# A change to a kernel

A Trainium2 kernel in Tile. Each change is traced through the code before it is run; then its result is given, and at the end why.

## The inputs

From the reference program:

~~~python
D_MODEL = 1024
BATCH = 1
SEQ = 256
DEPTH = 1
DN_HEADS = 8
DN_HEAD_DIM = 64
DN_WIDTH = DN_HEADS * DN_HEAD_DIM
DN_CONV = 3
DN_CHUNK = 64
ATT_GROUPS = ((128, 1), (512, 4), (2048, 16))
N_GROUPS = 3
ATT_HEADS_PER_GROUP = 8
ATT_HEAD_DIM = 64
ATT_HEADS = N_GROUPS * ATT_HEADS_PER_GROUP
ATT_WIDTH = ATT_HEADS * ATT_HEAD_DIM
ATT_OUT_WIDTH = ATT_HEADS_PER_GROUP * ATT_HEAD_DIM
ATT_BLOCK = 64
ALIBI_MAX = 8.0
D_FF = 2816
FFN_CONV = 3
IN_PROJ_SIZES = (3 * DN_WIDTH, DN_WIDTH, 2 * DN_HEADS, 2 * DN_HEADS,
                 ATT_WIDTH, ATT_WIDTH, ATT_WIDTH, D_MODEL, D_MODEL)
D_IN_PROJ = 3 * DN_WIDTH + DN_WIDTH + 4 * DN_HEADS + 3 * ATT_WIDTH + 2 * D_MODEL
EPS = 1e-6
NEG_INF = -1e30
DEPTH_2 = 2
CHUNK = 64
Q_BLOCK = 128
NORM_EPS = 1e-6
DA_HEADS = 4
DA_DK = 64
DA_DV = 2 * DA_DK
HG_HEADS = 4
HG_DK = 128
HG_DV = 128
ML_HEADS = 4
ML_DK = 128
ML_DV = 128
ML_CONV = 4
N_BRANCH = 3
BRANCH_W = 512
N_EXPERTS = 8
TOP_K = 2
N_DENSE = (DEPTH_2 + 1) // 2
def setup_inputs(seed=0):
    out = dict(first_inputs(seed))
    for name, value in second_inputs(seed + 1).items():
        if name != "x":
            out[name + "_2"] = value
    return out
def setup_inputs(seed=0):
    import zlib
    import numpy as np
    out = dict(_drawn_inputs(seed))
    spreads = {}
    factors = {'attn_q_norm_w': 5.659,
     'attn_k_norm_w': 5.367,
     'norm1_w_2': 7.156,
     'norm2_w_2': 4.037,
     'c_conv_b_2': 200.0,
     'a_qnorm_w_2': 8.0,
     'a_knorm_w_2': 8.0,
     'a_lambda_q2_2': 6.724,
     'a_lambda_k2_2': 3.206,
     'a_subln_w_2': 44.078,
     'b_lb_logits_2': 5.346,
     'b_gnorm_w_2': 8.0,
     'c_igate_b_2': 64.0,
     'c_norm_w_2': 46.805,
     'moe_router_b_2': 20.791,
     'c_conv_w_2': 2.682,
     'a_lambda_q1_2': 8.0,
     'a_lambda_k1_2': 7.286}
    for name, (base, spread) in spreads.items():
        noise = np.random.default_rng([zlib.crc32(name.encode()), seed]).standard_normal(out[name].shape)
        drawn = base * np.exp(spread * noise) if base else spread * noise
        out[name] = __import__('jax').numpy.asarray(drawn.astype(out[name].dtype))
    for name, factor in factors.items():
        out[name] = (out[name] * factor).astype(out[name].dtype)
    return out
~~~

## The kernel

This version passes the check below. Parts that the changes do not touch are left out, as marked.

~~~python
import math
from contextlib import ExitStack
from itertools import chain
import numpy as np
import concourse.bass as bass
import concourse.tile as tile
from concourse import mybir
import concourse._compat as _compat
def _quiet(msg, *args, **kwargs):
    pass
_compat.warn_once_per_call_stack = _quiet
_compat.log.warn_once_per_call_stack = _quiet
F = mybir.dt.float32
R = mybir.dt.float32r
BF = mybir.dt.bfloat16
I32 = mybir.dt.int32
U8 = mybir.dt.uint8
AF = mybir.ActivationFunctionType
OP = mybir.AluOpType
AX = mybir.AxisListType
PSUM = bass.MemoryType.PSUM
DRAM = bass.MemoryType.DRAM
S, D, DFF = 256, 1024, 2816
LINE = 32
MOVING = ("wh", "wl", "xTH", "xTL", "cond")
NE = 8
GATHER = 3, 4, 5, 6, 7
SCATTER = 0, 1
LOADS, SPLITS = 18, 5
LEAD = 6
P5 = 2
FILLM = (0, 0, 1, 1)
FILLH = (8, 7)
FILLD = ()
FILLA = ((0,), (1, 2), (3,), (4,))
MORDER = (0, 1, 2, 3)
HORDER = (1, 2, 0)
GT0 = ("g", "a")
GT1 = ("g", "g", "h")
GT2 = ("g",)
GT3 = ("h", "g")
GT4 = ("g",)
STEPS = (5,) * 11
WAIT1 = 3
WAIT2 = 2
PT2 = "m"
PT4 = "m"
P0 = (6, 0)
P1 = (4, None)
# ... lines 50 to 56 stand in the diff
MOD_ROWS = (0, 8, 32, 16, 24, 64)
EPS = 1e-6
BIG = 1e30
MAGIC = float(0x5F3759DF)
W = 2048
DIL = (1, 4, 16)
RAD = (64, 64, 64)
SLOPE = [2.0 ** (-8.0 * k / 24.0) for k in range(1, 25)]
def _ut(w, c0, n=256):
    return w[:, c0:c0 + n].reshape(8, 128, n).transpose(1, 0, 2).reshape(128, 8 * n)
def _un(w, k0, c0, kc=4, n=512):
    return w[k0:k0 + 128 * kc, c0:c0 + n].reshape(kc, 128, n).transpose(1, 0, 2).reshape(128, kc * n)
def _block1_units(i):
    w, u = i["w_in"][0], []
    u += [_ut(w, 256 * j) for j in range(6)]
    u += [_un(w, 512 * h, 1536) for h in range(2)]
    for c in (2, 3, 0, 1):
        u += [_un(w, 512 * h, 6688 + 512 * c) for h in range(2)]
    u += [_un(i["w_attn_out"][0], 0, 512 * c) for c in range(2)]
    u += [_un(i["w_dn_out"][0], 0, 512 * c) for c in range(2)]
    for c in range(2):
        u += [_un(i["w_o"][0], 512 * h, 512 * c) for h in range(2)]
    up, dn = i["w_ffn_up"][0], i["w_ffn_down"][0]
    for j in range(11):
        u += [_ut(up, 256 * j), _ut(up, DFF + 256 * j), _un(dn, 256 * j, 0, 2, 1024)]
    return u
def _attention_units(i):
    w, u = i["w_in"][0], []
    for b in range(4):
        for s in range(3):
            c = np.concatenate([w[:, 2080 + 1536 * s + 512 * g + 128 * b:][:, :128] for g in range(3)], axis=1)
            u += [_un(c, 512 * h, 0, 4, 384) for h in range(2)]
    return u
def _mixer_units(i, l):
# ... lines 91 to 97 left out
    for b in (2, 1, 0):
        for c in range(2):
            u += [_un(w, 512 * h, 5640 + 1024 * b + 512 * c) for h in range(2)]
            u.append(_un(i["w_branch_2"][l, b], 0, 512 * c))
# ... lines 102 to 113 left out
def _moe_units(i, e):
# ... lines 115 to 121 left out
    u.append(_un(w2, 2560, 0, 2, 1024))
    return u
def _vec_columns(i):
# ... lines 125 to 127 left out
    col = lambda a, n: a.reshape(n, 128).T
    two = lambda a: np.concatenate([a, a]).reshape(128, 1)
# ... lines 130 to 138 left out
    for l in range(2):
# ... lines 140 to 153 left out
        for k, r in enumerate(MOD_ROWS):
            bm[r:r + 8] = i["b_mod_2"][l].reshape(6, 8, 128)[k]
        put(f"bm{l}", bm)
    row = lambda a: np.broadcast_to(a.reshape(1, -1), (128, a.size))
# ... lines 158 to 162 left out
def _constants():
# ... lines 164 to 166 left out
    c["ident"] = p == f
    same = p // 64 == f // 64
# ... lines 169 to 194 left out
        both = np.concatenate([2 * np.arange(128), 2 * np.arange(128) + 1])[None, :]
# ... lines 196 to 210 left out
def _level_masks():
# ... lines 212 to 214 left out
    for b in (1, 2, 4, 8, 16, 32, 64):
        m.append((s // (2 * b) == t // (2 * b)) & (s // b % 2 == 0) & (t // b % 2 == 1))
# ... lines 217 to 219 left out
    o, at = {}, 0
# ... lines 221 to 224 left out
def pack(i):
    i = {k: np.ascontiguousarray(v) for k, v in i.items()}
    v = _vec_columns(i)
    a = {
# ... lines 229 to 236 left out
        "lam": np.stack([np.concatenate([np.broadcast_to(i[f"a_lambda_{n}_2"][l][None], (128, 64))
                                         for n in ("q1", "k1", "q2", "k2")], axis=1) for l in range(2)]),
# ... lines 239 to 248 left out
def sooner(n):
    def wrap(f):
        def traced(self, *args, **kw):
            with self.tc.high_priority(offset=n):
# ... lines 253 to 255 left out
class Prog:
    def __init__(self, tc, es, A, out, voff, dbg=None):
# ... lines 258 to 262 left out
        self.pools = {
            "sb": pool("sb", bufs=1),
            "mv": pool("mv", bufs=1, side="right"),
            "dr": pool("dr", bufs=1, space=DRAM),
            "pg": pool("pg", bufs=3, space=PSUM),
        }
        self.keep = {"wr": 4, "wh": 3, "wl": 3, "x": 2, "xTH": 1, "xTL": 1, "ty": 22, "vecs": 1, "ident": 1,
                     "identb": 1, "msc": 4, "modT": 2, "cond": 1, "one": 1, "iota": 1}
        self.raw_ring = self.pair_ring = None
        self.bufs, self.csts, self.mk, self.raws, self.ready = {}, {}, {}, {}, {}
# ... lines 273 to 275 left out
    def phase(self, name, ps, bufs):
        self.bufs, self.psb = bufs, ps
# ... lines 278 to 280 left out
        self.pools["ph"] = es.enter_context(self.tc.tile_pool(name=name, bufs=1))
        self.pools["ps"] = es.enter_context(self.tc.tile_pool(name=name + "ps", bufs=1, space=PSUM))
        return es
    def t(self, tag, shape, dt=F, name=None, bufs=None):
        self.n += 1
        if tag in self.keep:
            pool, b = self.pools["mv" if tag in MOVING else "sb"], self.keep[tag]
        else:
            pool, b = self.pools["ph"], self.bufs.get(tag, bufs or 1)
        return pool.tile(list(shape), dt, tag=tag, name=name or f"{tag}_{self.n}", bufs=b)
    def line(self, tag, n, dt=F):
        return self.t(tag, [128, -(-n // LINE) * LINE], dt)[:, :n]
    def p(self, tag, shape):
        self.n += 1
        if tag == "g":
            return self.pools["pg"].tile(list(shape), F, tag=tag, name=f"{tag}_{self.n}", bufs=3)
        return self.pools["ps"].tile(list(shape), F, tag=tag, name=f"{tag}_{self.n}", bufs=self.psb[tag])
# ... lines 298 to 307 left out
    def masks(self, *names):
        for n in names:
            o, w = self.coff[n]
            f = self.t("s1", [128, w])
# ... lines 312 to 327 left out
        for _ in range(3):
# ... lines 329 to 336 left out
    def load(self, arr, idx, j, width=W):
        w, n = width // 2, self.keep["wr"]
        if self.raw_ring:
            raw = self.raw_ring[self.nr % len(self.raw_ring)]
        else:
            own = self.nr < LEAD or (self.nr - LEAD) % (n + self.bufs.get("xr", 0)) < n
            raw = self.t("wr" if own else "xr", [128, w])
# ... lines 344 to 383 left out
        mm = self.nc.tensor.matmul
        mm(ps, lh, rh, start=first, stop=False)
        mm(ps, lh, rl, start=False, stop=False)
        mm(ps, ll, rh, start=False, stop=last)
# ... lines 388 to 390 left out
    def gemm_n(self, units, xh, xl, n, ps=None, first=True, last=True, toks=(0, 1), apart=False):
# ... lines 392 to 396 left out
        blocks = [range(b, b + kc) for b in range(0, len(ks), kc)] if not apart else [range(len(ks))]
# ... lines 398 to 412 left out
    def rows(self, pairs, xh, xl):
        out = [[] for _ in pairs]
        for t in range(2):
            for us, o in zip(pairs, out):
                ps = self.p(self.gtag(), [128, 512])
                for i, u in enumerate(us):
                    ks = [(h[:, k], l[:, k]) for h, l, kc in u for k in range(kc)]
                    for k, (h, l) in enumerate(ks):
                        self.three(ps[:, i * 256:i * 256 + 256], xh[:, t, k], xl[:, t, k], h, l, k == 0, k == 7)
                o.append(self.t("s2", [128, 512]))
                self.nc.scalar.activation(o[t], ps, AF.Copy)
        return out
    def columns(self, rows):
        out = [self.p("m", [128, 2, 256]) for _ in range(2)]
        for i, o in enumerate(out):
            for t in range(2):
                for b in range(2):
                    self.nc.tensor.transpose(o[:, b, t * 128:t * 128 + 128], rows[t][:, (2 * i + b) * 128:][:, :128],
                                             self.ident)
        return out
    def small(self, arr, n, xh, xl, idx=None):
        nc, w = self.nc, self.t("sw", [128, 8, n])
        h, l = self.t("swh", [128, 8, n], R), self.t("swl", [128, 8, n], R)
        src = self.A[arr] if idx is None else self.A[arr][idx]
        nc.sync.dma_start(w.rearrange("p k n -> p (k n)"), src)
# ... lines 438 to 443 left out
    def split_act(self, src, hi, lo, scale=None):
        nc = self.nc
        if scale is None:
            nc.scalar.activation(hi, src, AF.Copy)
            nc.vector.tensor_tensor(lo, src, hi.bitcast(F), OP.subtract)
        else:
            nc.scalar.activation(hi, src, AF.Copy, scale=scale)
            nc.vector.scalar_tensor_tensor(lo, src, scale, hi.bitcast(F), OP.mult, OP.subtract)
    @sooner(30)
    def to_t(self, nat, nb, scale, tag="s4", ptag="m"):
        nc = self.nc
        hi, lo = (self.xh, self.xl) if nb == 8 else (self.t(tag, [128, 2, nb, 128], R) for _ in range(2))
        for t in range(2):
            for b in range(0, nb, 4):
                ps = self.p(ptag, [128, 4, 128])
                for j in range(4):
                    nc.tensor.transpose(ps[:, j], nat[t][:, (b + j) * 128:(b + j + 1) * 128], self.ident)
                self.split_act(ps, hi[:, t, b:b + 4], lo[:, t, b:b + 4], scale)
        return hi, lo
    def norm_row(self, i):
        w, src = self.t("s4", [128, 1024]), self.A["nr"][i]
        self.nc.sync.dma_start(w, bass.AP(tensor=src.tensor, offset=src.offset, ap=[[0, 128], [1, 1024]]))
# ... lines 466 to 469 left out
    def norm_rows(self, t, scale, pin):
        nc, x, r = self.nc, self.x[t], self.inverse_rms(t)
        xn = self.t("s4", [128, 1024])
        for b in range(0, 8, 4):
            bs = slice(b * 128, b * 128 + 512)
            if scale is not None:
                last = nc.vector.scalar_tensor_tensor(xn[:, bs], x[:, bs], r, scale[:, bs], OP.mult, OP.mult)
# ... lines 477 to 482 left out
    def norm_turn(self, t, xn, scale, shift, ptag):
        nc = self.nc
        for b in range(0, 8, 4):
            ps = self.p(ptag, [128, 4, 128])
            for j in range(4):
                nc.tensor.transpose(ps[:, j], xn[:, (b + j) * 128:(b + j + 1) * 128], self.ident)
# ... lines 489 to 492 left out
    def modulated(self, ps, b, scale, shift, hi, lo):
        nc, v = self.nc, self.t("s2", [128, 4, 128])
# ... lines 495 to 501 left out
    def squares(self, t, c):
        ss, sq = self.t("ty", [128, 1]), self.t("s2", [128, 512], BF)
# ... lines 504 to 511 left out
    def head_norm(self, xs, nh, dh, outs, mul, add, scale=None, tag="s2"):
        nc, n = self.nc, len(xs)
        hv = lambda a: a.rearrange("p (h d) -> p h d", h=nh)
        ss = self.t("ty", [128, n, nh])
        for i, x in enumerate(xs):
            sq = self.t(tag, [128, nh, dh])
            nc.scalar.activation(sq, hv(x), AF.Square)
            nc.vector.tensor_reduce(ss[:, i], sq, AX.X, OP.add)
        r = self.rsqrt(ss, mul, add)
        for i, x in enumerate(xs):
            if scale and scale[i]:
                nc.vector.tensor_scalar(r[:, i], r[:, i], scale[i], None, OP.mult)
            nc.vector.tensor_tensor(hv(outs[i]), hv(x), r[:, i, :, None].to_broadcast([128, nh, dh]), OP.mult)
# ... lines 525 to 527 left out
    def setup(self):
# ... lines 529 to 533 left out
        self.constants("ident")
        self.vecs = self.t("vecs", [128, -(-self.nvec // LINE) * LINE])
        self.ident = self.csts["ident"]
        self.ident_b = self.t("identb", [128, 128], BF)
        self.one = self.t("one", [128, 32])
        nc.vector.memset(self.one, 1.0)
    @sooner(300)
    def conv3(self, ps, wname, blk0, out):
        nc = self.nc
        w = self.vec(wname)
        for b in range(2):
            j = 3 * (blk0 + b)
            nc.scalar.activation(out[:, b], ps[:, b], AF.Copy, scale=w[:, j + 1:j + 2])
# ... lines 547 to 550 left out
    def silu2(self, x, out, shape, tag="s2"):
# ... lines 552 to 555 left out
    def delta_in(self):
        nc = self.nc
        pn = {}
        self.qkv = {}
        for u in range(6):
# ... lines 561 to 564 left out
            c, s = self.t("s2", [128, 2, 256]), self.t("s2", [128, 2, 256])
# ... lines 566 to 568 left out
            for t in range(2):
                if u % 2 == 0:
                    pn[a, t] = self.p("m", [128, 512])
                for b in range(2):
                    c0 = (2 * (u % 2) + b) * 128
                    nc.tensor.transpose(pn[a, t][:, c0:c0 + 128], s[:, b, t * 128:t * 128 + 128], self.ident)
            if u % 2 == 1:
                for t in range(2):
                    o = self.qkv[a, t] = self.t("s2", [128, 512])
                    nc.scalar.activation(o, pn[a, t], AF.Copy, scale=0.5 if a == 2 else 1.0)
            if u == 4:
                qk = [self.qkv[a, t] for a in range(2) for t in range(2)]
                self.head_norm(qk, 8, 64, qk, 1.0, 4.0 * EPS, (0.125, 0.125, None, None))
        ps = self.small("wab", 32, self.xh, self.xl)
        ab = self.t("s1", [128, 256])
        nc.scalar.activation(ab[0:32], ps[0:32], AF.Copy)
        pt = self.p("m", [128, 2, 32])
        for t in range(2):
            nc.tensor.transpose(pt[:, t], ab[0:32, t * 128:t * 128 + 128], self.ident[0:32, 0:32])
        self.ab = self.t("ab", [128, 2, 32])
        nc.vector.tensor_copy(self.ab, pt)
    def delta(self):
        nc, mm = self.nc, self.nc.tensor.matmul
        y, m, e, l = (self.t("ty", [128, 2, 16]) for _ in range(4))
        nc.vector.tensor_tensor(y, self.ab[:, :, 0:16], self.vec("dtb")[:, None, :].to_broadcast([128, 2, 16]), OP.add)
# ... lines 594 to 601 left out
        nc.vector.scalar_tensor_tensor(g, m, -1.0, ea[:, None, :].to_broadcast([128, 2, 16]), OP.mult, OP.mult)
        be = self.t("dbe", [128, 2, 16])
        nc.scalar.activation(be, self.ab[:, :, 16:32], AF.Tanh, scale=0.5)
        nc.vector.tensor_scalar(be, be, 0.5, 0.5, OP.mult, OP.add)
# ... lines 606 to 608 left out
        for j, n in enumerate(("blk", "hA0", "hA1")):
            mm(pg[:, 32 + 32 * j:64 + 32 * j], self.cst(n), g, start=True, stop=True)
        G = self.t("dG", [128, 128])
        nc.vector.tensor_copy(G, pg)
        Gn = G[:, 0:32].rearrange("p (d t h) -> p d t h", d=2, t=2)
        eG, ek, bE = (self.t(n, [128, 2, 2, 8]) for n in ("deG", "dek", "dbE"))
        nc.scalar.activation(eG, Gn, AF.Exp)
        nc.vector.tensor_tensor(ek, G[:, 32:64].rearrange("p (t d h) -> p d t h", t=2, d=2), Gn, OP.subtract)
        nc.scalar.activation(ek, ek, AF.Exp)
        nc.vector.tensor_tensor(bE, be.rearrange("p t (d h) -> p d t h", d=2), eG, OP.mult)
        dec = self.t("ddec", [128, 8, 4])
        for par in range(2):
            ls = slice(64 * par, 64 * par + 64)
            src = G[ls, 64:128].rearrange("p (a h q) -> p a h q", a=8, q=2)[:, :, :, par]
            nc.scalar.activation(dec[ls], src, AF.Exp)
        kq = [self.t("s4", [128, 4, 2, 128]) for _ in range(2)]
        for t in range(2):
            for j, a in enumerate((1, 0)):
                pt = self.p("m", [128, 4, 128])
                for b in range(4):
                    nc.tensor.transpose(pt[:, b], self.qkv[a, t][:, b * 128:b * 128 + 128], self.ident)
                nc.scalar.activation(kq[t][:, :, j], pt, AF.Copy)
        AQ = {}
        Ad = self.pools["dr"].tile([128, 1024], F, name="inv_in")
        Yd = self.pools["dr"].tile([128, 1024], F, name="inv_out")
        for t in range(2):
            E = []
            br = []
            for d in range(2):
                gs = slice(8 * d, 8 * d + 8)
                rhs, rb = self.t("s2", [128, 8, 64]), self.t("s2", [128, 8, 64])
                tri = self.cst("tcf" if d == 0 else "tcb")
                nc.vector.tensor_tensor(rhs, g[:, t, gs][:, :, None].to_broadcast([128, 8, 64]),
                                        tri[:, None, :].to_broadcast([128, 8, 64]), OP.mult)
                nc.vector.tensor_tensor(rb, be[:, t, gs][:, :, None].to_broadcast([128, 8, 64]),
                                        self.cst("dlt")[:, None, :].to_broadcast([128, 8, 64]), OP.mult)
                pe = self.p("m", [128, 8, 64])
                mm(pe, self.cst("blk"), rhs, start=True, stop=False)
                mm(pe, self.ident_b, self.mk["mkf" if d == 0 else "mkb"][:, None, :].to_broadcast([128, 8, 64]),
                   start=False, stop=True)
                ee = self.t("s2", [128, 8, 64])
                nc.vector.tensor_tensor(ee, pe, Gn[:, d, t][:, :, None].to_broadcast([128, 8, 64]), OP.subtract)
                nc.scalar.activation(ee, ee, AF.Exp)
                E.append(ee)
                pb = self.p("m", [128, 8, 64])
                mm(pb, self.cst("blk"), rb, start=True, stop=True)
                AQ[t, d] = self.t("s4", [128, 8, 2, 64])
                br.append(pb)
            for par in range(2):
                ls = slice(64 * par, 64 * par + 64)
                pk = self.p("m", [128, 4, 2, 64])
                for b in range(4):
                    for a in range(2):
                        cs = slice(a * 64, a * 64 + 64)
                        mm(pk[64 * a:64 * a + 64, b], kq[t][ls, b, 0, cs], kq[t][ls, b, :, cs], start=True, stop=True)
                for d in range(2):
                    ev = E[d].rearrange("p (b q) i -> p b q i", q=2)[:, :, par]
                    nc.vector.tensor_tensor(
                        AQ[t, d].rearrange("p (b q) s i -> p b q s i", q=2)[:, :, par], pk,
                        ev[:, :, None, :].to_broadcast([128, 4, 2, 64]), OP.mult)
            for d in range(2):
                a_ = AQ[t, d][:, :, 0, :]
                nc.vector.tensor_tensor(a_, a_, br[d], OP.mult)
                if d == 0:
                    src = a_
                else:
                    src = self.t("s2", [128, 8, 64])
                    tmp = self.t("s2", [128, 8, 64])
                    nc.gpsimd.tensor_copy(tmp, a_)
                    nc.vector.transpose(src, tmp)
                for r in range(4):
                    c0 = 32 * (r % 2)
                    dst = bass.AP(tensor=Ad.tensor, offset=Ad.offset + (d * 64 + t * 4 + r) * 1024,
                                  ap=[[32, 32], [8 * 1024, 8], [1, 32]])
                    nc.sync.dma_start(dst, src[32 * r:32 * r + 32, :, c0:c0 + 32])
        U = self.t("s4", [128, 1024])
        nc.sync.dma_start(U, Ad)
        Y = self.t("s4", [128, 1024])
        pr = self.t("s4", [128, 1024])
        nc.gpsimd.memset(Y, 0.0)
        nc.gpsimd.memset(bass.AP(tensor=Y.tensor, offset=Y.offset, ap=[Y.ap[0], [33, 32]]), 1.0)
        av = lambda tl, off, dims: bass.AP(tensor=tl.tensor, offset=tl.offset + off, ap=[tl.ap[0]] + dims)
        for i in range(31):
            n, m = 31 - i, i + 1
            yv, pv = av(Y, m, [[32, m], [1, n]]), av(pr, 0, [[n, m], [1, n]])
# ... lines 694 to 795 stand in the diff
            else:
                nc.vector.tensor_tensor(self.od[t][P], self.od[t][P], of, OP.add)
            yield
    def delta_out(self, zs):
        nc = self.nc
        on = [self.t("s2", [128, 512]) for _ in range(2)]
        self.head_norm(self.od, 8, 64, on, 1.0 / 64, EPS)
        for t in range(2):
            nc.vector.tensor_tensor(on[t], on[t], zs[t], OP.mult)
        w = self.t("ty", [128, 1])
        nc.vector.tensor_scalar(w, self.vec("dnn"), 0.5, None, OP.mult)
        return self.to_t(on, 4, w)
    def attn_in(self, b):
        nc, out = self.nc, []
        raw = []
        xh, xl = (a.rearrange("p (k n t) -> p t k n", k=8, t=2) for a in self.xT)
        for s in range(3):
            i = 6 * b + 2 * s
            ps = self.gemm_n(self.units("wt", (i, i + 1), 4, 1536), xh, xl, 384)
            v = self.t("at3", [128, 2, 384]) if s == 2 else None
            for t in range(2):
                if s < 2:
                    raw.append(self.t("aq", [128, 384]))
                nc.scalar.activation(raw[-1] if s < 2 else v[:, t], ps[t], AF.Copy)
        self.head_norm(raw, 6, 64, raw, 1.0 / 64, EPS, tag="ap")
        for s in range(2):
            dst = self.t("at3", [128, 3, 256])
            for t in range(2):
                pt = self.p("a", [128, 3, 128])
                for g in range(3):
                    nc.tensor.transpose(pt[:, g], raw[2 * s + t][:, g * 128:g * 128 + 128], self.ident)
                nc.scalar.activation(dst[:, :, t * 128:t * 128 + 128], pt, AF.Copy,
                                     scale=self.awq if s == 0 else self.vec("akn"))
            out.append(dst)
        return *out, v
    def attn(self, fill):
        nc, mm = self.nc, self.nc.tensor.matmul
# ... lines 833 to 836 left out
        on = [self.t("on", [128, 512]) for _ in range(2)]
        def scores(i, qkv):
            qT, kT, _ = qkv
            h, qt = i // 2, i % 2
            L, qs = slice(64 * (h % 2), 64 * (h % 2) + 64), slice(qt * 128, qt * 128 + 128)
            bias, P = self.t("ap", [128, 512]), self.t("ap", [128, 512])
# ... lines 843 to 845 left out
            mm(pa[:, 0:256], qT[L, 0, qs], kT[L, 0, :], start=True, stop=True)
            for g in (1, 2):
                mm(pa[:, 128 + 128 * g:256 + 128 * g], qT[L, g, qs], kT[L, g, qs], start=True, stop=True)
            mx, sm = self.t("ty", [128, 1]), self.t("sm", [128, 1], bufs=4)
            nc.vector.tensor_tensor_reduce(P, pa, bias, 1.0, -3e38, OP.add, OP.max, mx)
            nc.vector.tensor_scalar(mx, mx, -1.0, None, OP.mult)
            nc.scalar.activation(P, P, AF.Exp, bias=mx, accum_out=sm)
            nc.vector.reciprocal(sm, sm)
            return P, sm
        def values(i, qkv, P, sm):
            v = qkv[2]
            h, qt = i // 2, i % 2
            PT = self.t("ap", [128, 512])
            pt = self.p("a", [128, 4, 128])
            for j in range(4):
                nc.tensor.transpose(pt[:, j], P[:, j * 128:j * 128 + 128], self.ident)
            nc.scalar.activation(PT, pt.rearrange("p j q -> p (j q)"), AF.Copy)
            po = self.p("a", [128, 64])
            for j, (t, g) in enumerate(((0, 0), (1, 0), (qt, 1), (qt, 2))):
                c = g * 128 + 64 * (h % 2)
                mm(po, PT[:, j * 128:j * 128 + 128], v[:, t, c:c + 64], start=(j == 0), stop=(j == 3))
            nc.vector.tensor_scalar(on[qt][:, h * 64:h * 64 + 64], po, sm, None, OP.mult)
        prev = None
        for b in range(4):
            qkv = self.attn_in(b)
            for i in range(4 * b, 4 * b + 4):
                cur = (i, qkv, *scores(i, qkv))
# ... lines 873 to 878 left out
        oh, ol = (self.t("s4", [128, 2, 4, 128], R) for _ in range(2))
        for qt in range(2):
            pt = self.p("a", [128, 4, 128])
            for b in range(4):
                nc.tensor.transpose(pt[:, b], on[qt][:, b * 128:b * 128 + 128], self.ident)
            self.split_act(pt.rearrange("p b (t q) -> p t b q", t=2), oh[:, :, :, qt::2], ol[:, :, :, qt::2])
        return oh, ol
    def block1(self):
        with self.phase("mix1", *MIX1):
# ... lines 888 to 890 left out
    def block1_mixer(self):
# ... lines 892 to 897 left out
        self.nc.vector.tensor_copy(self.ident_b, self.ident)
# ... lines 899 to 902 left out
        def gate(i, c):
            u = 8 + 4 * i + 2 * c
            ps = self.gemm_n(self.units("wa", (u, u + 1), 4), self.xh, self.xl, 512)
            for t in range(2):
                tg[i, c, t] = self.t("tg", [128, 512], bufs=8)
                nc.scalar.activation(tg[i, c, t], ps[t], AF.Tanh, scale=0.5)
        def z():
            ps = self.gemm_n(self.units("wa", (6, 7), 4), self.xh, self.xl, 512)
            for t in range(2):
                zs.append(self.t("zs", [128, 512], bufs=2))
                self.silu2(ps[t], zs[t], [128, 512], "ap")
        one = lambda i, c: (lambda: gate(i, c))
# ... lines 915 to 917 left out
        mix = [self.t("s4", [128, 1024]) for _ in range(2)]
# ... lines 919 to 938 left out
    def gated(self, out, tg, ps, first, tag="s2"):
# ... lines 940 to 946 left out
    def block1_ffn(self):
# ... lines 948 to 956 left out
        def up(j):
            pg, pu = self.up_product(lambda j: [self.unit("wa", 24 + 3 * j + i, 8) for i in range(2)], j)
            cg, cu, sg = (self.t("s2", [128, 2, 256]) for _ in range(3))
            self.conv3(pg, "ffc", 2 * j, cg)
            self.conv3(pu, "ffc", 22 + 2 * j, cu)
            nc.scalar.activation(sg, cg, AF.Silu)
            nc.vector.tensor_tensor(sg, sg, cu, OP.mult)
            hh, hl = self.t("s2", [128, 2, 256], R), self.t("s2", [128, 2, 256], R)
# ... lines 965 to 973 left out
    def ffn_loop(self, up, down, mod, gate, then):
        h, last = up(0), []
        for j in range(11):
            nx = up(j + 1) if j < 10 else None
            if j == 0:
                py = [[self.p("m", [128, 512]) for _ in range(2)] for _ in range(2)]
            w = self.unit(*down(j), 2)
            if j < 8:
                self.ffn_down(w, h, py, (0, 1), j == 0, False)
            else:
                last.append((w, h))
# ... lines 985 to 987 left out
        for _ in mod:
# ... lines 989 to 991 left out
        for t in range(2):
            for i in range(3):
                self.ffn_down(*last[i], py, (t,), False, i == 2)
            for c in range(2):
                self.residual(py[t][c], t, c, gate)
            turn.append(then(t))
        for f in turn:
            f()
    def ffn_down(self, u, hs, py, toks, first, last):
        hh, hl = hs
        for k, (h, l, _) in enumerate(u):
            for t in toks:
                ts = slice(t * 128, t * 128 + 128)
                for c in range(2):
                    cs = slice(c * 512, c * 512 + 512)
                    self.three(py[t][c], hh[:, k, ts], hl[:, k, ts], h[:, 0, cs], l[:, 0, cs],
# ... lines 1008 to 1015 left out
    def modulation(self, l, vs):
        nc, mm = self.nc, self.nc.tensor.matmul
# ... lines 1018 to 1024 left out
        def sums(some):
            ps, n = self.p("n", [128, 512]), 64 * len(some)
            for i in range(n // 32):
                mm(ps[32 * i:32 * i + 32], self.one, some[i // 2][1][:, 512 * (i % 2):][:, :512], start=True, stop=True,
                   tile_position=(0, 32 * i))
# ... lines 1030 to 1032 left out
            for i, (v, _) in enumerate(some):
                src = bass.AP(tensor=row.tensor, offset=row.offset + 64 * i * step,
                              ap=[[32 * step, 2], [128, 4], [1, 128]])
                nc.sync.dma_start(M[MOD_ROWS[v]:MOD_ROWS[v] + 8], src)
                if v in (2, 5):
                    todo.append([WAIT2, gate, v])
                elif v == 4:
                    todo.append([WAIT2, columns])
# ... lines 1041 to 1045 left out
        def columns():
            nc.vector.tensor_tensor(M[0:32], M[0:32], bm[0:32], OP.add)
            pt = self.p("n", [128, 32])
            nc.tensor.transpose(pt, M[0:32], self.ident[0:32, 0:32])
            T = self.t("modT", [128, 32], bufs=2)
            nc.vector.tensor_copy(T, pt)
            sc = [self.t("msc", [128, 8], bufs=4) for _ in range(2)]
            for j in range(2):
                nc.vector.scalar_tensor_tensor(sc[j], T[:, 16 * j + 8:16 * j + 16], 1.0, self.vec(f"n{j + 1}{l}"),
                                               OP.add, OP.mult)
            self.mod[l] = (sc[0], T[:, 0:8], sc[1], T[:, 16:24])
        some = []
        for n, v in enumerate(vs):
            acc = self.t("macc", [128, 1024], bufs=4)
            for k in range(8):
                ck = self.cond[:, k:k + 1]
                raw = self.t("rawm", [128, 1024], bufs=3)
                nc.sync.dma_start(raw, self.A["wm"][(l * 3 + v // 2) * 8 + k][:, 1024 * (v % 2):1024 * (v % 2) + 1024])
                if k:
                    i = nc.vector.scalar_tensor_tensor(acc, raw, ck, acc, OP.mult, OP.add)
                else:
                    i = nc.vector.tensor_scalar(acc, raw, ck, None, OP.mult)
                self.after(i, self.pins[1])
                tick()
                yield
            some.append((v, acc))
            if len(some) == 2 or n == len(vs) - 1:
                todo.append([WAIT1, sums, some])
                some = []
        while todo:
            tick()
            yield
    def gate_rows(self, l, j, tag="s4"):
        g, dr = self.t(tag, [128, 1024]), self.gates[l, j]
        self.nc.sync.dma_start(g, bass.AP(tensor=dr.tensor, offset=dr.offset, ap=[[0, 128], [1, 1024]]))
        return g
    @sooner(30)
    def residual(self, ps, t, c, gate, tag="s2"):
        nc = self.nc
        cs = slice(c * 512, c * 512 + 512)
# ... lines 1086 to 1153 left out
    def mlstm(self, l, fill):
        nc, mm = self.nc, self.nc.tensor.matmul
        hn = [self.t("m2", [128, 4, 128]) for _ in range(2)]
        sc = 0.25 * 128 ** -0.5
# ... lines 1158 to 1184 left out
        on = [self.t("tc", [128, 512]) for _ in range(2)]
# ... lines 1186 to 1263 left out
    def hgrn(self, l, fill):
        nc, mm = self.nc, self.nc.tensor.matmul
# ... lines 1266 to 1340 left out
        on = [self.t("h2", [128, 512]) for _ in range(2)]
# ... lines 1342 to 1347 left out
    def diff_in(self, l):
        nc = self.nc
        arr = f"wb{l}"
        self.dT = []
        wq = self.line("dwq", 1)
        nc.vector.tensor_scalar(wq, self.vec(f"qn{l}"), 0.125, None, OP.mult)
        raw = []
# ... lines 1355 to 1360 left out
        for s in range(2):
            dst = self.t("m4", [128, 4, 256])
            for t in range(2):
                pt = self.p("m", [128, 4, 128])
# ... lines 1365 to 1373 left out
    def diff(self, l, fill):
        nc, mm = self.nc, self.nc.tensor.matmul
# ... lines 1376 to 1387 left out
        for t in range(2):
            n, b0 = (128, 0) if t == 0 else (256, 128)
            ts = slice(t * 128, t * 128 + 128)
            P, sm, mx = [], self.t("ty", [128, 4, 2]), self.t("ty", [128, 4, 2])
            for h in range(4):
                L = slice(64 * (h % 2), 64 * (h % 2) + 64)
# ... lines 1394 to 1408 left out
            po = self.p("m", [128, 4, 128])
            for a in range(0, 4, 2):
                pt = self.p("h", [128, 2, 2, 128])
# ... lines 1412 to 1426 left out
        on = [self.t("tc", [128, 512]) for _ in range(2)]
# ... lines 1428 to 1448 left out
        for _ in fill:
# ... lines 1450 to 1453 left out
        for _ in fill:
# ... lines 1455 to 1460 left out
        for _ in chain(fill, self.branch(arr, 2, ya, mix)):
# ... lines 1462 to 1476 left out
    def ffn(self):
        nc = self.nc
        with self.phase("ffn2", *FFN):
# ... lines 1480 to 1487 left out
            def up(j):
                pg, pu = self.up_product(lambda j: [self.unit("wb0", 44 + 3 * j + i, 8) for i in range(2)], j)
# ... lines 1490 to 1498 left out
        nc, mm, x = self.nc, self.nc.tensor.matmul, self.x[t]
# ... lines 1500 to 1508 left out
    def route(self):
# ... lines 1510 to 1522 left out
        bc = lambda a: a.to_broadcast([128, 2, 8])
# ... lines 1524 to 1530 left out
    def weights(self):
        nc = self.nc
        p, m8, o1, o2, _ = self.picks
        mx, sm, dn = (self.t("ty", [128, 2]) for _ in range(3))
        bc = lambda a: a.to_broadcast([128, 2, 8])
# ... lines 1536 to 1548 left out
        nc, mm = self.nc, self.nc.tensor.matmul
# ... lines 1550 to 1555 left out
        nc, mm = self.nc, self.nc.tensor.matmul
# ... lines 1557 to 1562 left out
    def gather(self, e, base):
        nc, mm = self.nc, self.nc.tensor.matmul
        sc, sh = self.mod[1][2:4]
# ... lines 1566 to 1597 left out
        pt = self.p("g2", [128, 260])
# ... lines 1599 to 1607 left out
    def expert_up(self, e, j, g, prev):
        nc, u0, kc = self.nc, 33 * e + 6 * j, 4 if j < 5 else 2
        two = lambda u: self.gemm_n(self.units("we", (u, u + 1), 4), g[0], g[1], 512, toks=(0,))[0]
        h = self.turned(*prev) if prev and j == 5 else None
        p1 = two(u0)
        if prev and j < 5:
            h = self.turned(*prev)
        p3 = two(u0 + 2) if j < 5 else p1[:, 256:512]
# ... lines 1616 to 1619 left out
    def turned(self, e, j, g, hs):
# ... lines 1621 to 1627 left out
    def expert_down(self, e, j, g, hh, hl):
        u0, py = 33 * e + 6 * j, g[4]
# ... lines 1630 to 1633 left out
        else:
            u = self.unit("we", u0 + 2, 2)
            for c in range(2):
                cs = slice(c * 512, c * 512 + 512)
                for k, (h, l, _) in enumerate(u):
                    self.three(py[c], hh[:, 0, k], hl[:, 0, k], h[:, 0, cs], l[:, 0, cs], False, k == 1)
    def scatter(self, g, first, last):
        nc, mm, oT, cw, py = self.nc, self.nc.tensor.matmul, *g[2:]
# ... lines 1642 to 1654 left out
        for c in range(2):
            cs = slice(c * 512, c * 512 + 512)
            ys, yh, yl = ready[c] if last else rows(c)
            self.split_act(ys, yh, yl)
            for t in range(2):
                po = self.p("g" if last else "g2", [128, 512])
# ... lines 1661 to 1670 left out
    def experts(self, base):
        prev, nx, sc = None, list(self.gather(0, base))[-1], iter(())
        if not base:
            self.largest()
        for e in range(NE):
            g = nx
            for j in range(6):
# ... lines 1678 to 1684 left out
                if prev:
                    self.expert_down(*prev[:3], *h)
                    if j == 0:
                        sc = self.scatter(prev[2], e == 1, False)
# ... lines 1689 to 1692 left out
        for _ in self.scatter(prev[2], False, True):
# ... lines 1694 to 1697 left out
    def moe_body(self):
# ... lines 1699 to 1702 left out
        sc, sh = self.mod[1][2:4]
# ... lines 1704 to 1740 left out
def build(nc, shapes, voff, dbg=None, stop=None):
    A = {n: nc.dram_tensor(f"in_{n}_dram", s, d, kind="ExternalInput").ap() for n, (s, d) in shapes.items()}
# ... lines 1743 to 1754 left out
~~~

## The check

Each version is built for the chip and then run in the instruction-level simulator with its race detector on. The run must end, and the outputs must be finite and agree with the reference within bounds. A version can fail by a data race, a semaphore race, a deadlock, NaN or inf, wrong values, a read of memory that it has not written, or a refusal by the build. The simulator fills memory that was never written with NaN and refuses most reads of bytes that still belong to an earlier tile. Tile gives a tile its slot at its first write; tiles of one tag take their slots in the order in which the code first writes them, while other ready work may be reordered; a deadlock over slots is found when the kernel is built.

## Change 1, to the kernel above

~~~diff
--- before.py
+++ after.py
@@ -50,7 +50,7 @@
 P2 = (2, 1)
 P3 = (2, 4)
 P4 = (0, 1)
-MIX1 = {"m": 3, "a": 2}, dict(s4=7, s2=13, s1=2, at3=5, ap=6, aq=4, on=2, dT=4)
+MIX1 = {"m": 3, "a": 2}, dict(s4=8, s2=13, s1=2, at3=5, ap=6, aq=4, on=2, dT=4)
 FFN = {"m": 4, "n": 1}, dict(s4=5, s2=15, xr=4, xh=5, xl=5)
 MIX2 = {"m": 3, "h": 2}, dict(s4=5, hx=2, m4=2, m2=6, h2=5, ti=4, tc=4, y=3, tg=4, hs=2, mix=2, od=2, s1=7)
 MOE = {"m": 4, "g2": 1}, dict(s4=5, s2=8, xr=14, xh=4, xl=4)
@@ -694,102 +694,121 @@
             nc.vector.tensor_tensor(pv, av(U, 32 * i + m, [[0, m], [1, n]]), av(Y, i, [[32, m], [0, n]]), OP.mult)
             nc.vector.tensor_tensor(yv, yv, pv, OP.subtract)
         nc.sync.dma_start(Yd, Y)
-        DT = {}
-        for t in range(2):
+        TT = self.inverses(Yd, AQ)
+        kd, U, kqd = {}, {}, {}
+        for t in range(2):
+            bc = lambda s: s[:, :, None].to_broadcast([128, 8, 64])
+            hv = lambda x: x.rearrange("p (h e) -> p h e", h=8)
+            q, k, v = (hv(self.qkv[a, t]) for a in range(3))
             for d in range(2):
-                dt_ = self.t("dT", [128, 8, 32], bufs=4) if d == 0 else self.t("s1", [128, 8, 32])
-                for r in range(4):
-                    src = bass.AP(tensor=Yd.tensor, offset=Yd.offset + (d * 64 + t * 4 + r) * 1024,
-                                  ap=[[32, 32], [8 * 1024, 8], [1, 32]])
-                    nc.sync.dma_start(dt_[32 * r:32 * r + 32], src)
-                if d == 1:
-                    o = self.t("dT", [128, 8, 32], bufs=4)
-                    nc.vector.transpose(o, dt_)
-                    dt_ = o
-                DT[t, d] = dt_
-        kd, bv, kqd = {}, {}, {}
-        for d in range(2):
-            for t in range(2):
                 kqd[t, d] = self.t("s4" if d else "x", [128, 4, 2, 128])
-                bc = lambda s: s[:, :, None].to_broadcast([128, 8, 64])
-                hv = lambda x: x.rearrange("p (h e) -> p h e", h=8)
-                q, k, v = (hv(self.qkv[a, t]) for a in range(3))
-                kd[t, d], bv[t, d] = (self.t("s2", [128, 8, 64]) for _ in range(2))
+                tq, tk = self.t("s2", [128, 8, 64]), self.t("s2", [128, 8, 64])
+                kd[t, d], U[t, d] = (self.t("s2", [128, 8, 64]) for _ in range(2))
+                nc.vector.tensor_tensor(tq, q, bc(eG[:, d, t]), OP.mult)
+                tf = tq.rearrange("p h e -> p (h e)")
+                pt = self.p("m", [128, 4, 128])
+                for b in range(4):
+                    nc.tensor.transpose(pt[:, b], tf[:, b * 128:b * 128 + 128], self.ident)
+                nc.scalar.activation(kqd[t, d][:, :, 1], pt, AF.Copy)
+                nc.vector.tensor_tensor(U[t, d], v, bc(be[:, t, 8 * d:8 * d + 8]), OP.mult)
+                nc.vector.tensor_tensor(tk, k, bc(bE[:, d, t]), OP.mult)
                 nc.gpsimd.tensor_tensor(kd[t, d], k, bc(ek[:, d, t]), OP.mult)
-                nc.gpsimd.tensor_tensor(bv[t, d], v, bc(be[:, t, 8 * d:8 * d + 8]), OP.mult)
-                for j, (src, sc) in enumerate(((k, bE[:, d, t]), (q, eG[:, d, t]))):
-                    tmp = self.t("s2", [128, 8, 64])
-                    nc.vector.tensor_tensor(tmp, src, bc(sc), OP.mult)
-                    tf = tmp.rearrange("p h e -> p (h e)")
-                    pt = self.p("m", [128, 4, 128])
-                    for b in range(4):
-                        nc.tensor.transpose(pt[:, b], tf[:, b * 128:b * 128 + 128], self.ident)
-                    nc.scalar.activation(kqd[t, d][:, :, j], pt, AF.Copy)
+                pu, pw = self.p("m", [128, 8, 64]), self.p("m", [128, 4, 128])
+                for a in range(2):
+                    P, cs = slice(64 * a, 64 * a + 64), slice(64 * a, 64 * a + 64)
+                    for h in range(8):
+                        L = slice(64 * (h % 2), 64 * (h % 2) + 64)
+                        mm(pu[P, h], TT[t, d][P, h], U[t, d][P, h], start=True, stop=True)
+                        mm(pw[L, h // 2, cs], tk[P, h], TT[t, d][P, h], start=True, stop=True)
+                nc.scalar.activation(U[t, d], pu, AF.Copy)
+                nc.scalar.activation(kqd[t, d][:, :, 0], pw, AF.Copy)
         St = []
         for d in range(2):
             s_ = self.t("s2", [128, 4, 2, 64])
             nc.gpsimd.memset(s_, 0.0)
             St.append(s_)
         self.od = [self.t("s2", [128, 512]) for _ in range(2)]
-        chains = [self.delta_chain(d, AQ, DT, bv, kd, kqd, St[d], dec) for d in range(2)]
+        chains = [self.delta_chain(d, AQ, U, kd, kqd, St[d], dec) for d in range(2)]
         for _ in zip(*chains):
             pass
-    def delta_chain(self, d, AQ, DT, bv, kd, kqd, St, dec):
+    def inverses(self, Yd, AQ):
+        nc, mm = self.nc, self.nc.tensor.matmul
+        TT, TP = {}, {}
+        for t in range(2):
+            TP[t] = self.t("s4", [128, 2, 8, 64])
+            nc.gpsimd.memset(TP[t], 0.0)
+        for t in range(2):
+            for d in range(2):
+                T = TT[t, d] = TP[t][:, d]
+                raw, turned = (self.t("dT", [128, 8, 32], bufs=4) for _ in range(2))
+                for r in range(4):
+                    src = bass.AP(tensor=Yd.tensor, offset=Yd.offset + (d * 64 + t * 4 + r) * 1024,
+                                  ap=[[32, 32], [8 * 1024, 8], [1, 32]])
+                    nc.sync.dma_start(raw[32 * r:32 * r + 32], src)
+                nc.vector.transpose(turned, raw)
+                across, plain = (raw, turned) if d == 0 else (turned, raw)
+                for r in range(4):
+                    R4 = slice(32 * r, 32 * r + 32)
+                    nc.scalar.activation(T[R4, :, 32 * (r % 2):32 * (r % 2) + 32], across[R4], AF.Copy)
+                py, px = self.p("m", [128, 8, 32]), self.p("m", [128, 8, 32])
+                y = self.t("s1", [128, 8, 32])
+                b1 = 1 - d
+                blocks = []
+                for a in range(2):
+                    p0 = 64 * a
+                    q0, q1 = (p0, p0 + 32) if d == 0 else (p0 + 32, p0)
+                    blocks.append((q0, q1, slice(q0, q0 + 32), slice(q1, q1 + 32)))
+                for q0, q1, Q0, Q1 in blocks:
+                    for h in range(8):
+                        mm(py[Q1, h], AQ[t, d][Q0, h, 0, 32 * b1:32 * b1 + 32], plain[Q0, h], start=True, stop=True,
+                           tile_position=(q0, q1))
+                for q0, q1, Q0, Q1 in blocks:
+                    nc.vector.tensor_scalar(y[Q1], py[Q1], -1.0, None, OP.mult)
+                for q0, q1, Q0, Q1 in blocks:
+                    for h in range(8):
+                        mm(px[Q0, h], y[Q1, h], across[Q1, h], start=True, stop=True, tile_position=(q1, q0))
+                for q0, q1, Q0, Q1 in blocks:
+                    nc.scalar.activation(T[Q0, :, 32 * b1:32 * b1 + 32], px[Q0], AF.Copy)
+        return TT
+    def delta_chain(self, d, AQ, U, kd, kqd, St, dec):
         nc, mm = self.nc, self.nc.tensor.matmul
         for s in range(4):
             c = s if d == 0 else 3 - s
             t, a = c // 2, c % 2
-            p0 = 64 * a
-            q0, q1 = (p0, p0 + 32) if d == 0 else (p0 + 32, p0)
-            b1 = 1 if d == 0 else 0
-            P, Q0, Q1 = slice(p0, p0 + 64), slice(q0, q0 + 32), slice(q1, q1 + 32)
-            cs = slice(a * 64, a * 64 + 64)
-            v = u = bv[t, d]
+            P = slice(64 * a, 64 * a + 64)
+            v = U[t, d]
             if s:
                 p1 = self.p("m", [128, 4, 128])
                 for b in range(4):
-                    mm(p1[P, b], kqd[t, d][:, b, 0, cs], St[:, b], start=True, stop=True)
-                nc.vector.tensor_tensor(u[P], u[P], p1[P].rearrange("p b (q e) -> p (b q) e", q=2), OP.subtract)
+                    mm(p1[P, b], kqd[t, d][:, b, 0, P], St[:, b], start=True, stop=True)
+                nc.vector.tensor_tensor(v[P], v[P], p1[P].rearrange("p b (q e) -> p (b q) e", q=2), OP.subtract)
             yield
-            p2 = self.p("m", [128, 8, 64])
-            for h in range(8):
-                mm(p2[Q0, h], DT[t, d][Q0, h], u[Q0, h], start=True, stop=True, tile_position=(q0, q0))
-            nc.scalar.activation(v[Q0], p2[Q0], AF.Copy)
-            yield
-            p3 = self.p("m", [128, 8, 64])
-            for h in range(8):
-                mm(p3[Q1, h], AQ[t, d][Q0, h, 0, 32 * b1:32 * b1 + 32], v[Q0, h], start=True, stop=True,
-                   tile_position=(q0, q1))
-            nc.vector.tensor_tensor(u[Q1], u[Q1], p3[Q1], OP.subtract)
-            yield
-            p4 = self.p("m", [128, 8, 64])
-            for h in range(8):
-                mm(p4[Q1, h], DT[t, d][Q1, h], u[Q1, h], start=True, stop=True, tile_position=(q1, q1))
-            nc.scalar.activation(v[Q1], p4[Q1], AF.Copy)
-            yield
+            po = self.p("m", [128, 4, 128])
+            if s:
+                for b in range(4):
+                    mm(po[P, b], kqd[t, d][:, b, 1, P], St[:, b], start=True, stop=False)
+                if s < 3:
+                    for par in range(2):
+                        L = slice(64 * par, 64 * par + 64)
+                        sv, dc = St[L, :, par], dec[L, (a * 2 + t) * 2 + d]
+                        nc.vector.tensor_tensor(sv, sv, dc[:, :, None].to_broadcast([64, 4, 64]), OP.mult)
             if s < 3:
                 pS = self.p("m", [128, 4, 64])
                 for h in range(8):
                     L = slice(64 * (h % 2), 64 * (h % 2) + 64)
                     mm(pS[L, h // 2], kd[t, d][P, h], v[P, h], start=True, stop=True)
-            po = self.p("m", [128, 4, 128])
-            for b in range(4):
-                if s:
-                    mm(po[P, b], kqd[t, d][:, b, 1, cs], St[:, b], start=True, stop=False)
-                for q in range(2):
-                    h = 2 * b + q
-                    mm(po[P, b, 64 * q:64 * q + 64], AQ[t, d][P, h, 1], v[P, h], start=(s == 0),
-                       stop=(s == 0 or q == 1))
-            if s < 3:
                 for par in range(2):
                     L = slice(64 * par, 64 * par + 64)
                     sv = St[L, :, par]
                     if s == 0:
                         nc.vector.tensor_copy(sv, pS[L])
                     else:
-                        dc = dec[L, (a * 2 + t) * 2 + d]
-                        nc.vector.tensor_tensor(sv, sv, dc[:, :, None].to_broadcast([64, 4, 64]), OP.mult)
                         nc.vector.tensor_tensor(sv, sv, pS[L], OP.add)
+            for b in range(4):
+                for q in range(2):
+                    h = 2 * b + q
+                    mm(po[P, b, 64 * q:64 * q + 64], AQ[t, d][P, h, 1], v[P, h], start=(s == 0),
+                       stop=(s == 0 or q == 1))
             of = po[P].rearrange("p b n -> p (b n)")
             if s < 2:
                 nc.scalar.activation(self.od[t][P], of, AF.Copy)
~~~

### Trace

1. Hunks.
- `MIX1`: `s4` goes from 7 to 8 slots.
- The `DT` loop is replaced by `self.inverses(Yd, AQ)`. This adds two `TP` tiles (`s4`, [128, 2, 8, 64]), `raw` and `turned` (`dT`), `y` (`s1`), and `py`, `px` (`m`).
- The preparation loop runs t outer, d inner. It adds `tq`, `tk`, `U` (`s2`) and `pu`, `pw` (`m`). `kqd[..., 0]` now comes from `pw`.
- `delta_chain` loses `p2`, `p3` and `p4`. The four `St` matmuls into `po` are issued first, then the `pS` group, then the `AQ` matmuls into `po`.

2. Accumulation flags in `po`. The tile is [128, 4, 128] fp32, 2 KiB a partition, one bank. P covers two quadrants for every b.
- Old order for s ≥ 1: start on b=0, two accumulating matmuls on b=0, then start on b=1. Each group ended before the next start.
- New order: `mm(po[P, b], kqd[t, d][:, b, 1, P], St[:, b], start=True, stop=False)` for b = 0, 1, 2, 3 in a row, and only later the eight `AQ` matmuls with `start=(s == 0)`.
- The Trainium skill, "PSUM — Partial Sum Buffer", states that a matmul with the first flag clears the written-bits of the whole bank on the quadrants it writes. A later matmul without the flag overwrites where the bit is clear, and no error is raised.
- Trip s=0: every `AQ` matmul has start and stop, and nothing accumulates, so the result is right.
- Trip s=1, d=0: c=1, t=0, a=1, P=64:128. After b=0 the bits are set on columns 0:128. The start of b=1 clears them and sets 128:256. After b=3 only 384:512 are set.
- The `AQ` matmuls for h=0..5 (columns 0:384) find clear bits and overwrite. Only h=6 and h=7 add.
- Trips s=2 and s=3 behave the same, in both directions.
- Could `pS` restore the bits? It is another live tile, so another bank, and it leaves `po` alone.
- Could the order interleave back? The accumulating matmuls need `v[P]`, which comes from the subtract of `p1`. The four start matmuls need only `St` and `kqd`, and they precede the others in the code on the same tile. They are all issued first.
- The term q·state is lost for six of eight heads in three of four chunks. The values are finite and wrong, unless something earlier stops the run. How large the term is depends on the decay `g`, whose lines 594 to 601 are left out.

3. PSUM slots of `m`, three of them. `zip` alternates the two chains, with yields after the `p1` part and at the end of each trip. The allocation order per trip is `p1`(d0), `p1`(d1), `po`(d0), `pS`(d0), `po`(d1), `pS`(d1). Each `p1` is freed by its subtract. At s ≥ 1 `po`(d0) is held while `pS`(d0) takes a slot: two of three, and both finish without needing a later tile. At s=0 `pS` is written first and freed by its copy. The generator yields 8 times, the last after the final add, so all work is traced. In the preparation loop `pt`, `pu` and `pw` make three, and `pt` is drained independently. No cycle forms.

4. `dT`, four slots: `raw` and `turned` for each (t, d), two per trip. Both die inside their trip, at the `px` matmuls at the latest. `y` in `s1` (two slots) dies at `px`, and `ab` died earlier. These rotate freely.

5. `s4`, eight slots. Live at the memsets of `TP`: four `AQ`, then `U`, `Y`, `pr`, seven in all. `kq` died at `pk`. `TP[0]` takes the eighth slot and `TP[1]` waits for `U` or `pr`, which end with the 31-step loop. Afterwards 4 `AQ` + 2 `TP` + 2 `kqd` (d=1) make 8, which fits exactly. Whether the attention output `oh`, `ol` (two more `s4` tiles) is live here depends on lines 892 to 917 of `block1_mixer`, which are partly left out. The old code at 7 slots gives a bound: it held 4 `AQ` + `U`, `Y`, `pr` = 7 at once, so no other `s4` tile was live across the inversion, and the printed code creates none between it and the chains. The extra slot costs 4 KiB a partition; the phase total cannot be formed.

6. `s2`, 13 slots. Six `qkv` tiles are live. First writes per trip are `tq`, `U`, `tk`, `kd`. Trip (0,0) peaks at 10 and keeps 8. Trip (0,1) peaks at 12 and keeps 10. After t=0 the three `qkv[·, 0]` die, leaving 7. Trip (1,0) peaks at 11, trip (1,1) at 13. Then `qkv` is gone: 8 + 2 `St` + 2 `od` = 12. It fits.

7. Row tiles in one bank.
- `py`: a=0, d=0 uses tile (0, 32), and a=1 uses (64, 96). These are different row tiles, but the output quadrants are 1 and 3, so they are disjoint. `px` likewise writes quadrants 0 and 2.
- `pu[P, h]`: row tile a writes quadrants of P only, so these are disjoint too.
- `pw[L, h // 2, cs]`: operands `tk[P, h]`, `TT[P, h]` start at 64a, and the output starts at 64(h % 2). For a=0, h=6 the write is row tile 0 into partitions 0:64. For a=1, h=0 it is row tile 64 into partitions 0:64 of the same bank. The same PSUM page says two row tiles writing one bank × quadrant together collide.
- Order on TensorE: pu(0,6), pw(0,6), pu(0,7), pw(0,7), pu(1,0), pw(1,0), pu(1,1), pw(1,1). pw(0,7) writes 64:128 from row tile 0 and pw(1,1) writes 64:128 from row tile 64, with three matmuls between them and no wait shown.
- This is a possible conflict. In the old code each `pk`, `p2`..`p4` and `pS` tile had one row tile per quadrant. Whether a wait is placed between these writes is not shown by the printed lines. It would be met before the chains, and before any output is compared.

8. Written bytes. `TP` is zeroed whole, and the diagonal and off-diagonal blocks are then copied in. `y[Q1]` and `px[Q0]` are read only where written. `pu` and `pw` are covered fully: a gives both halves, and h gives both L and all four b. `p1[P]` and `po[P]` are read on written partitions. No unwritten read appears.

9. Algebra for d=0. Old: v0 = DT0ᵀu0 and v1 = DT1ᵀ(u1 − Aᵀv0), so T[Q0, b1] must be −DT0·A·DT1, where DT equals `across`. `py` = Aᵀ·`plain[Q0]` = Aᵀ·DT0ᵀ, and `px` = yᵀ·DT1 = −DT0·A·DT1, which matches. `pw` = tkᵀ·T, so `p1` = Tᵀ·tk·S, as needed. The decay multiply on `St` follows both readers in the code, so Tile orders it after them. The GpSimd instructions touch SBUF only.

10. Weighing. The cleared bits in `po` are certain on every schedule, and the simulator follows those bits, so the delta output should lose its state term for heads 0 to 5. The row-tile conflict in `pw` would come earlier, but it needs matmuls several places apart to overlap, so it is only possible. The certain fault ranks first, and the forecast is finite wrong values.

Verdict before the run: it gives wrong values (chance of passing: 6 in 100).

### Result

The version failed with a data race.

~~~text
PsumBankConflict: PSUM bank conflict (core 0): PE WRITE(m_211_1206) and the earlier PE WRITE(m_211_1206) both use PSUM bank 5, partitions 0-31, and nothing orders them: the earlier instruction is PE instruction #1109 and engine PE is only synchronized with PE instructions through #1093. PSUM collision: two Tensor Engine matmuls from different row tiles (stationary operands at SBUF partitions 0 and 64, tiling mode 64x64) write the same PSUM bank quadrant (partitions 0-63 and 0-63) without ordering. The PE array runs different row tiles of one tiling mode concurrently; on trn2 this is NRT error 1004 (PSUM_COLLISION) at 4 or more fp32 columns per matmul and silently wrong sums at 1-2 columns.
Prior Instruction I-1220 :  PE Matmult out=[dt.float32@m_211_1206_set+384:[[512, 64], [1, 64]]] in=[dt.float32@s4_182_986_set+384:[[1024, 64], [1, 64]], dt.float32@s2_206_1192_set+384:[[512, 64], [1, 64]]] start_tensor_calc=True stop_tensor_calc=True tile_size=(64, 64) tile_position=(0, 0) 
Current Instruction I-1224 :  PE Matmult out=[dt.float32@m_211_1206_set+64:[[512, 64], [1, 64]]] in=[dt.float32@s4_182_986_set+65536:[[1024, 64], [1, 64]], dt.float32@s2_206_1192_set+32768:[[512, 64], [1, 64]]] start_tensor_calc=True stop_tensor_calc=True tile_size=(64, 64) tile_position=(64, 0) 
~~~

## Trying a fix

Step 7 found it: m_211_1206 is `pw`; I-1220 is h=6 of row tile 0, I-1224 h=0 of row tile 64, both into partitions 0-63 of bank 5. Each row tile needs its own `pw` bank. Step 2's cleared bits in `po` need mending too.

~~~diff
--- before.py
+++ after.py
@@ -714,13 +714,14 @@
                 nc.vector.tensor_tensor(tk, k, bc(bE[:, d, t]), OP.mult)
                 nc.gpsimd.tensor_tensor(kd[t, d], k, bc(ek[:, d, t]), OP.mult)
-                pu, pw = self.p("m", [128, 8, 64]), self.p("m", [128, 4, 128])
+                pu = self.p("m", [128, 8, 64])
                 for a in range(2):
-                    P, cs = slice(64 * a, 64 * a + 64), slice(64 * a, 64 * a + 64)
+                    P = slice(64 * a, 64 * a + 64)
+                    pw = self.p("m", [128, 4, 64])
                     for h in range(8):
                         L = slice(64 * (h % 2), 64 * (h % 2) + 64)
                         mm(pu[P, h], TT[t, d][P, h], U[t, d][P, h], start=True, stop=True)
-                        mm(pw[L, h // 2, cs], tk[P, h], TT[t, d][P, h], start=True, stop=True)
+                        mm(pw[L, h // 2], tk[P, h], TT[t, d][P, h], start=True, stop=True)
+                    nc.scalar.activation(kqd[t, d][:, :, 0, P], pw, AF.Copy)
                 nc.scalar.activation(U[t, d], pu, AF.Copy)
-                nc.scalar.activation(kqd[t, d][:, :, 0], pw, AF.Copy)
         St = []
         for d in range(2):
@@ -787,5 +788,5 @@
             if s:
                 for b in range(4):
-                    mm(po[P, b], kqd[t, d][:, b, 1, P], St[:, b], start=True, stop=False)
+                    mm(po[P, b], kqd[t, d][:, b, 1, P], St[:, b], start=(b == 0), stop=False)
                 if s < 3:
                     for par in range(2):
~~~

Each `pw` bank now sees one row tile. `pu` and two `pw` tiles fill the three `m` slots, and `pt` drains without any of them, so no cycle is expected. In `po` only b=0 clears the bits; b=1..3 overwrite their own columns and every `AQ` matmul then adds. Passing is likely. Chance of passing: 83 in 100.

The patched version stopped with an error in the simulator.

~~~text
RuntimeError: I-1482: start=False matmul into m_250_1462 outside an open accumulation group in that PSUM bank (none started, already stopped, or the data belongs to another group): missing start=True?
~~~

### A second try, on top of the first

The row-tile conflict is gone; the first patch fell short in `po`, as its flags there were half mended. Counting up from tile `m_250_1462`, with tiles numbered too: state matmuls 1463-1466, decay 1467 and 1468, `pS` tile 1469, its matmuls 1470-1477, adds 1478 and 1479, then `AQ` h=0 and h=1 at 1480 and 1481. I-1482 is therefore h=2. The matmul for h=1 carries `stop=(s == 0 or q == 1)`, which closes the one group that b=0 opened for the bank, while h=2..7 still have to add. The state matmuls of b=1..3 without start were accepted inside that group. The change put all starts ahead of these stops. The repair has to keep the group open until h=7.

~~~diff
--- before.py
+++ after.py
@@ -810,5 +810,5 @@
                     h = 2 * b + q
                     mm(po[P, b, 64 * q:64 * q + 64], AQ[t, d][P, h, 1], v[P, h], start=(s == 0),
-                       stop=(s == 0 or q == 1))
+                       stop=(s == 0 or h == 7))
             of = po[P].rearrange("p b n -> p (b n)")
             if s < 2:
~~~

For s ≥ 1 the matmul of b=0 opens one group, the other state matmuls and h=0..6 stay inside it, and h=7 closes it before `of` is read. At s=0 each matmul still starts and stops by itself. No tile is added. The risk is that h=7's stop is not taken for the earlier columns, or that a numerical fault in `inverses` now shows; the algebra of step 9 makes the latter unlikely. Chance of passing: 87 in 100.

The patched version passed the check.

The pass confirms the combination of separate `pw` banks, one start and one late stop in `po`; the two hunks of the first try were never run apart, and the patched version was not run on a chip. It cures the fault and keeps the change's order. Its price is one more tile and one more ScalarE copy per trip: each trip now writes four `m` tiles in three slots, so the second `pw` waits for the copy out of `pt`. "every `AQ` matmul then adds" holds for s ≥ 1 only.

## Why change 1 failed

The Trainium skill, "PSUM — Partial Sum Buffer", decides the first fault: different row tiles may not access one bank × quadrant at the same time, software must synchronise them, and disjoint columns do not help. In `pw` the row tile followed a and the output partitions followed `h % 2`. The matmuls write 64 columns, so a chip would be exposed whenever two of them overlap (not run). Before the change `kqd[t, d][:, :, 0]` came from transposes over all 128 partitions, so no two row tiles met there.

The run after it applied a second rule to these matmuls: with `start=False` each has to fall inside an open accumulation group of its bank. The same page gives `last_mm` no observable effect on hardware, so the early stop broke the simulator's rule only. The four starts are the fault that a chip would meet there, since each clears the bank's written-bits. The old order closed each b's group before it started the next.

The trace in hindsight. Step 7 found the exact pair and then called it "a possible conflict", because "Whether a wait is placed between these writes is not shown". Step 10 ranked it second since "it needs matmuls several places apart to overlap". That assumed the detector reports actual overlap in time. It reports writes that nothing orders, so distance in the queue is no protection.

The printed loop puts no copy or other dependency between a=0 and a=1 on `pw`. Step 7 itself noted that this conflict precedes the chains. It was certain and first.

Step 2's fault in `po` was not reached by the run of change 1, and no run showed its wrong values. Step 10 also took it for granted that the simulator would carry these matmuls through to wrong values; the later error shows that it can stop at a `start=False` matmul outside an open group. Once the race was gone, the next run stopped in `po` at a stop that the first try had left in place. The patched version has both `start=(b == 0)` and `stop=(s == 0 or h == 7)`. Step 6's counts 10, 12, 11, 13, 12 recount correctly; the printed code gives `zs` its own tag, and step 6 holds if the lines left out keep no other `s2` tile live there.

To carry over. When a loop moves matmul operands between start partitions (0 and 64 here) while the output partitions follow another index, list row tile, bank and output quadrants per matmul. Two row tiles of one tiling mode on one bank × quadrant with no wait or explicit drain between them are a fault however many matmuls separate them, and it ranks ahead of wrong values compared only at the end. When accumulation groups on disjoint columns of one bank × quadrant are interleaved, put the only start on the first matmul issued there and, for this simulator, the only stop on the last. Groups that each end before the next starts may keep their own flags.
